# A change to a kernel

A Trainium2 kernel in raw Bass. Each change is traced through the code before it is run; then its result is given, and at the end why.

## The inputs

From the reference program:

~~~python
D_MODEL = 1024
BATCH = 1
SEQ = 512
DEPTH = 2
D_MIX = D_MODEL
D_SGU = D_MIX // 2
SGU_GROUPS = 4
SGU_GROUP_DIM = D_SGU // SGU_GROUPS
CHUNK = 128
D_ATTN = D_MIX - D_SGU
N_HEADS = 4
HEAD_DIM = D_ATTN // N_HEADS // 2
V_HEAD_DIM = 2 * HEAD_DIM
ROT_DIM = HEAD_DIM // 4
ROPE_THETA = 500000.0
Q_BLOCK = 128
D_FF = 2816
CONV_WIDTH = 3
EPS = 1e-6
D_IN = 2 * D_SGU + 3 * D_ATTN
_first_inputs = first_inputs
_narrow_inputs = first_inputs
DEPTH_2 = 1
D_RNN = D_MODEL // 2
RNN_BLOCKS = 8
RNN_BLOCK = D_RNN // RNN_BLOCKS
CONV_WIDTH_2 = 4
LRU_C = 8.0
N_HEADS_2 = 8
HEAD_DIM_2 = 64
N_KV = 2
REP = N_HEADS_2 // N_KV
D_ATT = N_HEADS_2 * HEAD_DIM_2
CMP_LEN = 32
CMP_STRIDE = 16
CMP_HIDDEN = 256
SLC_BLOCK = 64
SLC_TOPK = 16
WINDOW = 512
Q_BLOCK_2 = 64
D_FF_2 = 4 * D_MODEL
NEG = -1e30
FORCED = 1e4
_drawn_inputs = setup_inputs
def setup_inputs(seed=0):
    out = dict(first_inputs(seed))
    for name, value in second_inputs(seed + 1).items():
        if name != "x":
            out[name + "_2"] = value
    return out
def setup_inputs(seed=0):
    import zlib
    import numpy as np
    out = dict(_drawn_inputs(seed))
    spreads = {}
    factors = {'ada_b_2': 4.934,
     'conv_b_2': 7.848,
     'lru_ba_2': 64.0,
     'lru_bx_2': 24.291,
     'cmp_pos_k_2': 8.0,
     'cmp_pos_v_2': 3.628,
     'norm_rnn_out_2': 4.921,
     'norm_att_out_2': 4.714,
     'post_norm_mix_2': 3.405,
     'pre_norm_mlp_2': 3.27,
     'post_norm_mlp_2': 3.619}
    for name, (base, spread) in spreads.items():
        noise = np.random.default_rng([zlib.crc32(name.encode()), seed]).standard_normal(out[name].shape)
        drawn = base * np.exp(spread * noise) if base else spread * noise
        out[name] = __import__('jax').numpy.asarray(drawn.astype(out[name].dtype))
    for name, factor in factors.items():
        out[name] = (out[name] * factor).astype(out[name].dtype)
    return out
~~~

## The kernel

This version passes the check below. Parts that the changes do not touch are left out, as marked.

~~~python
from contextlib import ExitStack
import numpy as np
import concourse.bass as bass
from concourse import mybir
F32 = mybir.dt.float32
F32R = mybir.dt.float32r
I32 = mybir.dt.int32
ALU = mybir.AluOpType
ACT = mybir.ActivationFunctionType
AX = mybir.AxisListType
P = 128
S = 512
NT = S // P
D = 1024
DT = D // P
DEPTH = 2
HALF = D // 2
HT = HALF // P
HEADS = 4
# ... lines 20 to 23 left out
EPS = 1e-6
# ... lines 25 to 28 left out
ROT = 16
# ... lines 30 to 32 left out
LOOK = 3
LO_PARTS = 4
ADA_AT = (4, 5, 6, 8, 10, 11, 12, 13)
SLOPES = [2.0 ** (-8.0 * (h + 1) / HEADS2) for h in range(HEADS2)]
# ... lines 37 to 46 left out
ADA_T = 6 * DT
ADA_W = ADA_T * P // 2
FT = 2 * FF // P
# ... lines 50 to 56 left out
def constants():
    ident = np.eye(P, dtype=np.float32)
    half = ROT // 2
# ... lines 60 to 75 left out
    spread = np.stack([0.125 / np.array(SLOPES[e::2], np.float32) for e in range(2)])
    spread = np.repeat(spread, P // 2, axis=0).astype(np.float32)
    return np.concatenate([ident, rot.T, causal, alibi, alibi_c, invf, seen, slopes, spread], axis=1)
C_ID, C_ROT, C_CAUSAL, C_ALIBI = 0, P, 2 * P, 2 * P + S
# ... lines 80 to 83 left out
C_QSCALE = C_SLOPE + HEADS2
# ... lines 85 to 87 left out
        self.kind, self.quarters, self.g0 = kind, quarters, g0
# ... lines 89 to 94 left out
def plan():
    order, g = {}, 0
    def add(name, kind, quarters):
        nonlocal g
        order[name] = Stripe(kind, quarters, g)
        order[name].index = len(order) - 1
        g += quarters
    for l in range(DEPTH):
        for name, kind in (("vs", "T"), ("u", "F"), ("va", "T")):
# ... lines 104 to 109 left out
        for j in range(1, FG):
            add(("up", l, j), "U", 4)
# ... lines 112 to 114 left out
    add(("kvs",), "F", 4)
    add(("cmp", 0), "C", 4)
    add(("kw",), "W", 3)
# ... lines 118 to 125 stand in the diff
        add(("ff2", j - 1), "D4", 4)
    add(("ff2", FG2 - 1), "D4", 4)
    mixed = {"kvs": ("kvs",), "cmp0": ("cmp", 0), "kw": ("kw",), "cmp1": ("cmp", 1), "g_rnn": ("g_rnn",)}
    first = order["kvs",].g0
    for i, (name, q) in enumerate(MIXED):
# ... lines 131 to 133 left out
def raw_quarter(kind, raw, q):
    if kind == "F":
        return raw[:, :].rearrange("p (k c) -> p k c", k=DT)[:, :, q * P:(q + 1) * P]
    if kind == "Q":
        c = (q % 2) * 256 + (q // 2) * P
        return raw[:, :].rearrange("p (k c) -> p k c", k=DT)[:, :, c:c + P]
    if kind == "W":
        w = (P, P, 24)[q]
        return raw[:, 0:DT * 280].rearrange("p (k c) -> p k c", k=DT)[:, :, q * P:q * P + w]
    if kind in ("T", "C"):
        return raw[:, q * 1024:(q + 1) * 1024]
# ... lines 145 to 150 stand in the diff
    if kind in ("F", "U", "Q"):
        return part[:, slot, :].rearrange("p (k c) -> p k c", k=DT)
    if kind == "W":
        w = (P, P, 24)[q]
# ... lines 155 to 160 stand in the diff
    def __init__(self):
        self.n, self.f, self.use = [0] * 8, [0] * 8, {}
    def take(self, key, bank, quarter=None, counted=True):
        self.use[key] = (bank, self.n[bank], self.f[bank], quarter)
        self.n[bank] += 1
        if quarter is None and counted:
            self.f[bank] += 1
    def turned(self, key, bank):
        self.use[key] = (bank, self.n[bank], self.f[bank], None)
        self.f[bank] += 1
# ... lines 171 to 184 left out
def beside_units():
    beside, ready = {}, {}
    def add(tile, steps):
        k = 0
        for n, count in steps:
            beside[n] = (tile, k, count)
            k += count
        assert k == (DT if tile[0] == "q2" else HT)
        ready[n + 1] = tile
# ... lines 194 to 205 left out
UNITS = attention_units()
NU = len(UNITS)
PV_BEFORE = [sum(1 for x in UNITS[:v] if x[1] != "c") for v in range(NU + 1)]
def bank_plan(st):
# ... lines 210 to 214 left out
    def norm(e, bank=7):
        b.take(("norm", e), 3 if e == ("final",) else bank, counted=False)
        b.take(("rstd", e), bank)
        if e == ("final",):
            b.take(("rstd", ("mix2",)), 5)
# ... lines 220 to 302 left out
    b.take(("q2", 0), 6, st["q2",].g0)
    b.take(("norm", ("rnn",)), 7, counted=False)
# ... lines 305 to 312 stand in the diff
                b.take(("S2", n, m), 2 * (n % 2) + m)
        if 0 <= n - 2 < NU:
            for m in range(2):
                b.turned(("T2", n - 2, m), 4 + m)
        u = n - 3
# ... lines 318 to 329 stand in the diff
        b.n[4 + t] += 2 * FG2
    for m in range(DT):
        b.take(("yT", m), m % 4)
    b.take(("norm", ("post_mlp",)), 4, counted=False)
    return b
def norm_plan():
    out, sq, adds, sums = {}, 0, 0, 0
    def add(e, k):
        nonlocal sq, adds, sums
        out[e] = (len(out), sq, k, adds, sums)
        sums += HEADS if e[0] == "sub" else 1
        sq += k
        if e not in RING:
            adds += k - sums_of(e)
    for l in range(DEPTH):
# ... lines 345 to 357 stand in the diff
        for name, n in (("sgu", HT), ("sub", HEADS), ("act", 2 * FG)):
            out[(name, l)] = k
            k += n
    for name, n in (("mix2", DT), ("cmp", 2), ("rnn", HT), ("att", HT), ("mlp", DT), ("act2", 4 * FG2)):
# ... lines 362 to 365 left out
def build(nc, a):
    STR = plan()
    BK = bank_plan(STR)
    NRM = norm_plan()
    SPL = split_plan()
    stripes = list(STR.values())
    by_quarter = sorted(((st, q) for st in stripes for q in range(st.quarters)), key=lambda x: x[0].at[x[1]])
    with ExitStack() as ctx:
        def sb(name, shape, dt=F32, where=ctx):
            return where.enter_context(nc.sbuf_tensor(name, shape, dt))
        def sem(name):
            return ctx.enter_context(nc.semaphore(name))
        rt = sb("rt", [P, HEADS * NT])
        rstd = sb("rstd", [P, HEADS * NT + 1])
        ms = sb("ms", [P, 2 * NT])
        cpar = sb("cpar", [P, 17])
        small = sb("small", [P, 48])
        fgw = sb("fgw", [P, DT, 2])
        sb("to_tiles", [P, 88])
        raw = [sb(f"raw{i}", [P, 4096]) for i in range(2)]
        w_hi = sb("w_hi", [P, 4, 1024], F32R)
# ... lines 387 to 390 left out
        n_hi = sb("n_hi", [P, DT, S], F32R)
        n_lo = sb("n_lo", [P, DT, S], F32R)
        zb = sb("zb", [P, 4096])
        zc = sb("zc", [P, 2048])
        with ExitStack() as part:
            za = sb("za", [P, 4096], F32, part)
        x_hi = sb("x_hi", [P, 4, S], F32R)
        x_lo = sb("x_lo", [P, 4, S], F32R)
        zy = sb("zy", [P, 4096])
        with ExitStack() as part:
            tb = sb("tb", [P, 3, S], F32, part)
        cb_hi = sb("cb_hi", [P, 16, 64], F32R)
        sb("rest_of_tb", [P, S])
        sq = sb("sq", [P, 2, S])
        ss = sb("ss", [P, 2, S])
        blkw = sb("blkw", [P, 2, HT, P])
        with ExitStack() as part:
            rotF = sb("rotF", [P, 2, S], F32, part)
        cb_lo = sb("cb_lo", [P, 16, 64], F32R)
        zd = sb("zd", [P, 3328])
        cw2 = [sb(f"cw2_{i}", [P, 2, P]) for i in range(2)]
        ones = sb("ones", [P, P])
# ... lines 413 to 416 left out
        banks = ctx.enter_context(nc.psum_tensor("ps", [P, 8 * S], F32))
        ps = [banks[:, i * S:(i + 1) * S] for i in range(8)]
        full = [sem(f"full{i}") for i in range(8)]
        free = [sem(f"free{i}") for i in range(8)]
        landed = [sem(f"landed{i}") for i in range(2)]
        whi_ready, wlo_ready = sem("whi_ready"), sem("wlo_ready")
        quarter_done = sem("quarter_done")
# ... lines 424 to 434 left out
        h_set = sem("h_set")
# ... lines 436 to 438 left out
        rawhi_ready, rawlo_ready = sem("rawhi_ready"), sem("rawlo_ready")
        u_scaled, up_scaled = sem("u_scaled"), sem("up_scaled")
        val_ready, hi_ready, lo_ready = sem("val_ready"), sem("hi_ready"), sem("lo_ready")
        dve_seq = sem("dve_seq")
        act_seq = sem("act_seq")
        vss_ready, vroot_ready, vn_ready, qk_ready = (sem("vss_ready"), sem("vroot_ready"), sem("vn_ready"),
                                                      sem("qk_ready"))
        max_ready, exp_ready, probs_ready, pv_done = (sem("max_ready"), sem("exp_ready"), sem("probs_ready"),
                                                      sem("pv_done"))
        conv_begun, conv_tap, silu_done, par_ready = (sem("conv_begun"), sem("conv_tap"), sem("silu_done"),
                                                      sem("par_ready"))
        xr_begun, gate_set, decay_ready, rootm_ready, rnn_ready, gr_ready = (
            sem("xr_begun"), sem("gate_set"), sem("decay_ready"), sem("rootm_ready"), sem("rnn_ready"),
            sem("gr_ready"))
        sp_abs, sp_ready = sem("sp_abs"), sem("sp_ready")
        sub_root, sub_rstd = sem("sub_root"), sem("sub_rstd")
        y_zero, y_sent = sem("y_zero"), sem("y_sent")
# ... lines 456 to 461 stand in the diff
                e.wait_ge(full[b], f + 1)
            else:
                e.wait_ge(quarter_done, quarter + 1)
            return ps[b]
        def emptied(e, key):
            b, n = BK[key][:2]
            e.wait_ge(free[b], n + 1)
        def freed(key):
            return free[BK[key][0]]
        def tiles(buf, k=4):
            return buf.rearrange("p (t s) -> p t s", t=k)
        ident = const[:, C_ID:C_ID + P]
# ... lines 474 to 512 left out
        mod = more[:, 0:ADA_T]
        gs1, gs2, pg1, pg2 = (more[:, 48 + 8 * i:56 + 8 * i] for i in range(4))
# ... lines 515 to 527 left out
        ghid = tiles(zd[:, 2624:2752], 2)
        hidden = zd[:, 1152:1408]
        rn = [zy[:, i * 512:(i + 1) * 512] for i in range(8)]
        decays, inputs = rn[0:4], rn[4:8]
        roots = [zc[:, 0:512], zd[:, 1408:1920], zd[:, 1920:2432], zd[:, 2752:3264]]
        rb = [zc[:, i * 512:(i + 1) * 512] for i in range(4)]
# ... lines 534 to 539 stand in the diff
        def landed_value(st):
            return 32 * (st.index // 2 + 1)
        def row_view(name):
# ... lines 543 to 550 left out
        def _(sp):
            def room(name):
                i = STR[name].index
                if i >= 2:
                    old = stripes[i - 2]
                    sp.wait_ge(whi_ready, old.end())
# ... lines 557 to 561 left out
            def load_f(name, w):
                slot = room(name)
# ... lines 564 to 566 left out
            def load_qk(l, i):
                slot = room(("qk", l, i))
# ... lines 569 to 571 left out
            def load_out(name, l, k0):
                slot = room((name, l))
# ... lines 574 to 667 left out
            for name, k0 in (("out2r", 0), ("out2", HT)):
                slot = room((name,))
# ... lines 670 to 700 left out
        def _(pool):
            pool.memset(ones[:, :], 1.0).then_inc(ones_set, 1)
            pool.memset(eps, EPS).then_inc(ones_set, 1)
# ... lines 704 to 706 left out
            def lo(g, value, used):
                st, q = by_quarter[g]
                if used is not None:
                    pool.wait_ge(quarter_done, used)
                pool.wait_ge(whi_ready, value)
                parts = (split_quarter(st.kind, w_lo, g % 4, q), raw_quarter(st.kind, raw[st.index % 2], q),
# ... lines 713 to 725 stand in the diff
                        pool.affine_select(out=sguw, in_=sguw, compare_op=ALU.is_ge, fill=0.0, base=0,
                                           pattern=[[0, DEPTH * 4], [-1, P]], channel_multiplier=1)\
# ... lines 728 to 735 left out
        def _(act):
# ... lines 737 to 739 left out
            def hi(g, landed_at, used):
                st, q = by_quarter[g]
# ... lines 742 to 749 left out
            def ensure(upto):
                for g in range(ahead[0], min(upto, len(by_quarter))):
                    first = [first_in[g], 16] if g < 2 else [landed[0], 32]
                    hi(g, first if g < 3 else landed_value(by_quarter[g][0]), g - 3 if g >= 4 else None)
                ahead[0] = max(ahead[0], min(upto, len(by_quarter)))
            def square(e, i, src, ready, scale=1.0):
                _, _, _, adds, sums = NRM[e]
                act.wait_ge(*ready)
                if i < sums_of(e):
                    used = sums + max(i - 1, 0)
                    if used >= 1:
                        act.wait_ge(sums_ready, used)
                    dst = ss[:, i % 2, :]
                else:
                    n = adds + i - sums_of(e)
                    if n >= 2:
                        act.wait_ge(sq_used, n - 1)
                    dst = sq[:, n % 2, :]
                act.activation(dst, src, ACT.Square, scale=scale).then_inc(sq_ready, 1)
            def ring_square(e, f, src, ready):
                act.wait_ge(*ready)
                if f >= 4:
                    act.wait_ge(ring_used, RING[e] + f - 3)
                act.activation(ring[f % 4], src, ACT.Square).then_inc(sq_ready, 1)
# ... lines 774 to 776 left out
            def root(e, width):
                num, sums = NRM[e][0], NRM[e][4]
                n = NT * HEADS if e[0] == "sub" else NT
                b = BK["norm", e][0]
                act.wait_ge(sums_ready, sums + n // NT)
                if num >= 1:
                    act.wait_ge(rstd_ready, num)
                act.activation(rt[:, 0:n], ps[b][:, 0:n], ACT.Sqrt, bias=eps, scale=1.0 / width)\
                    .then_inc(free[b], 1)
            def split_hi(k, src, dst):
                act.wait_ge(val_ready, k + 1)
                act.activation(dst, src, ACT.Copy).then_inc(hi_ready, 1)
            def split_tiles(name, count, at, shift=None):
                for f in range(count):
                    k = SPL[name] + f
                    if shift is None:
                        split_hi(k, tb[:, k % 3, :], n_hi[:, at + f, :])
                    else:
                        act.wait_ge(val_ready, k + 1)
                        act.activation(n_hi[:, at + f, :], tb[:, k % 3, :], ACT.Identity, bias=shift(f))\
                            .then_inc(hi_ready, 1)
# ... lines 798 to 1095 left out
            def turned_out(v):
                _, br, i = UNITS[v]
# ... lines 1098 to 1108 left out
            for n in range(NU + 4):
# ... lines 1110 to 1119 left out
                if n < NU:
                    hp, br, i = UNITS[n]
                    act.wait_ge(max_ready, 32 + n + 1)
                    for m in range(2):
                        slope = SLOPES[2 * hp + m]
                        if br == "c":
                            sc = scores2[n % 3][:, 0, 124 * m:124 * m + 124]
                            act.activation(sc, sc, ACT.Exp, scale=slope).then_inc(exp_ready, 1)
                        else:
                            sc = scores2[n % 3][:, m, 0:(i + 1) * P]
                            c = 2 * (n % 2) + m
                            act.activation(sc, sc, ACT.Exp, bias=nmx[:, c:c + 1], scale=slope,
                                           accum_out=lsum[:, c:c + 1]).then_inc(exp_ready, 1)
                if 0 <= n - 2 < NU and UNITS[n - 2][1] == "c":
                    turned_out(n - 2)
                if n >= 12 and (n - 12) % 9 == 0:
# ... lines 1136 to 1159 stand in the diff
                if not first:
                    act.wait_ge(lo_ready, SPL["act2",] + 4 * j)
                for t in range(4):
                    run_ahead(t)
                    act.wait_ge(quarter_done, STR["ff1", 0].g0 + t + 1 if first else gq + t + 1 + 8 * (j - 1))
                    act.activation(rb[t], ps[t][:, :], ACT.Relu).then_inc(free[t], 1)
                if last:
                    run_ahead(4)
                    run_ahead(5)
                    act.wait_ge(quarter_done, gq + 4 + 8 * (j - 1))
# ... lines 1170 to 1203 left out
        def _(dve):
            chain = [0]
            def link(ins):
                chain[0] += 1
                ins.then_inc(dve_seq, 1)
                dve.wait_ge(dve_seq, chain[0])
            def add_square(e, i):
                _, sq0, _, adds, _ = NRM[e]
                k = sums_of(e)
                if i < k:
                    return
                n = adds + i - k
                dve.wait_ge(sq_ready, sq0 + i + 1)
                if i >= 2 * k:
                    dve.wait_ge(sq_used, n + 1 - k)
                c = i % k
                dve.tensor_tensor(ss[:, c, :], ss[:, c, :], sq[:, n % 2, :], ALU.add).then_inc(sq_used, 1)
            def norm_rstd(e):
                emptied(dve, ("norm", e))
                dve.reciprocal(rstd[:, 0:NT], rt[:, 0:NT]).then_inc(rstd_ready, 1)
                return filled(dve, ("rstd", e))[:, :]
            def rstd_read(e):
                b = BK["rstd", e][0]
                dve.tensor_copy(rstd[:, HEADS * NT:HEADS * NT + 1], ps[b][:, S - 1:S]).then_inc(free[b], 1)
            def split_lo(k, src, hi_, lo_):
                dve.wait_ge(hi_ready, k + 1)
                dve.tensor_tensor(lo_, src, hi_, ALU.subtract).then_inc(lo_ready, 1)
# ... lines 1231 to 1235 left out
                dve.tensor_copy(factor, norm_rstd(e)).then_inc(freed(("rstd", e)), 1)
                emptied(dve, ("rstd", e))
            def norm_split(e, name, count, src, gain, at, shift=None):
                factors = norm_rstd(e) if e != ("mix2",) else filled(dve, ("rstd", e))[:, :]
                def lo_(f):
                    k = SPL[name] + f
                    hi_ = n_hi.bitcast(F32)[:, at + f, :]
                    if shift is None:
                        split_lo(k, tb[:, k % 3, :], hi_, n_lo[:, at + f, :])
                    else:
                        dve.wait_ge(hi_ready, k + 1)
                        dve.scalar_tensor_tensor(n_lo[:, at + f, :], tb[:, k % 3, :], shift(f), hi_,
                                                 ALU.add, ALU.subtract).then_inc(lo_ready, 1)
                for f in range(count):
                    k = SPL[name] + f
                    t = tb[:, k % 3, :]
                    if k >= 3:
                        dve.wait_ge(lo_ready, k - 2)
                    dve.scalar_tensor_tensor(t, src(f), gain(f), factors, ALU.mult, ALU.mult).then_inc(val_ready, 1)
                    if f >= 1:
                        lo_(f - 1)
                rstd_read(e)
                lo_(count - 1)
# ... lines 1259 to 1267 left out
            def angles():
                dve.wait_ge(lam_in, 16 * 8)
                for i in range(2):
                    ins = dve.tensor_tensor(lamp[:, 2 * i:2 * i + 2, :], lamv[:, 4 * i:4 * i + 2, :],
# ... lines 1272 to 1346 left out
            for l in range(DEPTH):
# ... lines 1348 to 1439 left out
                            dve.tensor_tensor_reduce(scores[n % 2][:, m, 0:w], filled(dve, ("S", l, n, m))[:, 0:w],
                                                     causal[:, S - w:S], 1.0, LOWEST, ALU.add, ALU.max,
                                                     mxs[:, c:c + 1]).then_inc(freed(("S", l, n, m)), 1)
# ... lines 1443 to 1553 left out
                def ada_step(k):
# ... lines 1555 to 1558 left out
                    else:
                        dve.wait_ge(ada_used, DT * l + k)
                        ins = dve.scalar_tensor_tensor(ada_sum, ada_w, cpar[:, 16:17], ada_sum, ALU.mult, ALU.add)
# ... lines 1562 to 1603 left out
            for t in range(HT):
                dve.wait_ge(xr_begun, t + 1)
                b = filled(dve, ("x_rnn", t))
                for back in (1, 2, 3):
                    ins = dve.scalar_tensor_tensor(xc[:, t, back:S], b[:, 0:S - back],
# ... lines 1609 to 1649 left out
            for n in range(NU + 4):
# ... lines 1651 to 1654 left out
                    dve.tensor_copy(factor, filled(dve, ("rstd", ("rnn",)))[:, :]).then_inc(freed(("rstd", ("rnn",))), 1)
# ... lines 1656 to 1717 left out
                if 0 <= v < NU and v % 9 == 8:
                    hp = v // 9
                    dve.wait_ge(pv_done, 32 + PV_BEFORE[v + 1])
                    dve.tensor_copy(oT[:, hp, :], ps[6][:, :]).then_inc(freed(("O2", hp)), 1)
                    emptied(dve, ("O2", hp))
                if n >= 13 and (n - 13) % 9 == 0:
# ... lines 1724 to 1749 stand in the diff
            gq = STR["ff1", 1].g0
            def square_steps(j):
                for t in range(4):
                    dve.wait_ge(free[t], n0[t] + j + 1)
                    dve.tensor_tensor(rb[t], rb[t], rb[t], ALU.mult).then_inc(val_ready, 1)
            def ff2_steps(quarter, after=None, tiles_=range(DT)):
                for m in tiles_:
                    if after is not None and m == DT - 2:
                        dve.wait_ge(tile6_done, 2)
                    else:
                        dve.wait_ge(quarter_done, quarter + m // 2 + 1)
                    dve.tensor_tensor(y[:, m, :], y[:, m, :], ps[4 + m % 4][:, :], ALU.add)\
                        .then_inc(free[4 + m % 4], 1)
# ... lines 1763 to 1780 left out
            ff2_steps(gq + 8 * (FG2 - 1), ("post_mlp",))
# ... lines 1782 to 1787 left out
            for t in range(NT):
                for j in range(2):
                    part = out_rows[:, t, j * S:(j + 1) * S]
# ... lines 1791 to 1793 left out
        def _(pe):
            def bank(key):
                b, n = BK[key][:2]
                if n:
                    pe.wait_ge(free[b], n)
                return ps[b]
            def quarter(g):
                pe.wait_ge(whi_ready, g + 1)
                pe.wait_ge(wlo_ready, g + 1)
                return w_hi[:, g % 4, :], w_lo[:, g % 4, :]
            def product(out, l_hi, l_lo, r_hi, r_lo, start, stop):
                pe.matmul(out, l_hi, r_hi, start=start, stop=False)
                pe.matmul(out, l_hi, r_lo, start=False, stop=False)
                return pe.matmul(out, l_lo, r_hi, start=False, stop=stop)
# ... lines 1808 to 1818 left out
            def ring_sums(e, fs, weights):
                out = ps[BK["norm", e][0]]
                width = weights(0).shape[1]
                for f in fs:
                    if f == 0:
                        bank(("norm", e))
                    pe.wait_ge(sq_ready, NRM[e][1] + f + 1)
                    for t in range(NT):
                        last = pe.matmul(out[:, t * width:(t + 1) * width], ring[f % 4][:, t * P:(t + 1) * P], weights(f),
                                         start=(f == 0 and t == 0), stop=(f == DT - 1 and t == NT - 1))
                    last.then_inc(ring_used if f < DT - 1 else sums_ready, 1)
            def spread(e, c0=0, norm=None):
                pe.wait_ge(rstd_ready, NRM[norm or e][0] + 1)
                out = bank(("rstd", e))
                for t in range(NT):
                    last = pe.transpose(out[:, t * P:(t + 1) * P], rstd[:, c0 + t:c0 + t + 1].to_broadcast([P, P]), ident)
                last.then_inc(full[BK["rstd", e][0]], 1)
            def norm_sum(e):
                norm_sums(e)
                spread(e)
# ... lines 1839 to 1939 left out
            for l in range(DEPTH):
# ... lines 1941 to 2064 left out
                parts = [quarter(g0), quarter(g0 + 1)]
                outs = [bank(("outa", l, m)) for m in range(4)]
                for k in range(HT):
                    pe.wait_ge(lo_ready, SPL["sub", l] + k + 1)
                    for m in range(4):
                        wh, wl = parts[m // 2]
# ... lines 2071 to 2073 left out
                        if k == HT - 1:
                            last.then_inc(quarter_done if m % 2 else full[BK["outa", l, m][0]], 1)
                    if k == 0:
                        head_sums(HEADS - 1)
                    if k == 1:
                        pe.wait_ge(rstd_ready, NRM["sub", l][0] + 1)
                        spread_head(HEADS - 1)
# ... lines 2081 to 2087 stand in the diff
                        pe.wait_ge(wlo_ready, g + t + 1 + turn)
                        pe.wait_ge(free[t], n0[t] + j)
                    def one(t, k):
                        wh, wl = w_hi[:, (g + t) % 4, :], w_lo[:, (g + t) % 4, :]
                        last = product(ps[t][:, :], wh[:, k * P:(k + 1) * P], wl[:, k * P:(k + 1) * P],
                                       n_hi[:, k, :], n_lo[:, k, :], k == 0, k == DT - 1)
                        if k == DT - 1:
                            last.then_inc(quarter_done, 1)
                    if split is not None:
                        ready(0)
                        ready(1)
                        for k in range(DT):
# ... lines 2100 to 2105 stand in the diff
                        for k in range(DT):
                            pe.wait_ge(rawlo_ready, RAW[raw] + k + 1)
                            one(0, k)
                            one(1, k)
                            if k == 5:
                                norm_sums(raw)
# ... lines 2112 to 2117 left out
                def down(g, j, turn, kn, split, beside=None, x_h=x_hi, x_l=x_lo, slot=0):
                    pe.wait_ge(lo_ready, split + kn * j + kn)
                    for q in range(4):
                        pe.wait_ge(whi_ready, g + q + 1 + turn)
                        pe.wait_ge(wlo_ready, g + q + 1 + turn)
                        wh, wl = w_hi[:, (g + q) % 4, :], w_lo[:, (g + q) % 4, :]
# ... lines 2124 to 2236 left out
            def query_products(t, first, count):
                wh, wl = quarter(STR["q2",].g0 + t)
                if first == 0:
                    bank(("q2", t))
                out = ps[BK["q2", t][0]]
                for k in range(first, first + count):
                    last = product(out[:, :], wh[:, k * P:(k + 1) * P], wl[:, k * P:(k + 1) * P],
# ... lines 2244 to 2260 stand in the diff
            norm_sums(("rnn",))
            query_products(0, 7, 1)
            block_results(1)
            def beside_products(n):
                if n not in BESIDE:
                    return
                (name, t), first, count = BESIDE[n]
                if name == "q2":
                    query_products(t, first, count)
# ... lines 2270 to 2276 stand in the diff
                if n == 0:
                    beside_products(n)
# ... lines 2279 to 2321 left out
                if 0 <= v < NU and UNITS[v][1] != "c":
# ... lines 2323 to 2334 left out
                    for kt in range(i + 1):
                        for m in range(2):
                            last = pe.matmul(outs[m], v2[0 if br == "s" else 1][:, kt, 64 * g:64 * g + 64],
# ... lines 2338 to 2368 stand in the diff
            up(gq, FG2 - 1)
            down(gq + 4, FG2 - 2, 8 * (FG2 - 2), 4, SPL["act2",])
            def rows_of_y(first, end):
                for m in range(first, end):
                    pe.wait_ge(y_scaled, m + 1)
                    to_rows(("yT", m), y[:, m, :])
# ... lines 2375 to 2400 left out
~~~

## The check

Each version is built for the chip and then run in the instruction-level simulator with its race detector on. The run must end, and the outputs must be finite and agree with the reference within bounds. A version can fail by a data race, a semaphore race, a deadlock, NaN or inf, wrong values, a read of memory that it has not written, or a refusal by the build. The simulator fills memory that was never written with NaN and refuses most reads of bytes that still belong to an earlier tile.

## Change 1, to the kernel above

~~~diff
--- before.py
+++ after.py
@@ -118,8 +118,8 @@
     add(("cmp", 1), "C", 4)
     add(("g_rnn",), "F", 4)
     add(("q2",), "F", 4)
-    add(("out2r",), "D4", 4)
-    add(("out2",), "D4", 4)
+    add(("out2r",), "H", 4)
+    add(("out2",), "H", 4)
     add(("ff1", 0), "F", 4)
     for j in range(1, FG2):
         add(("ff1", j), "F", 4)
@@ -145,6 +145,9 @@
     if kind == "U":
         v = raw[:, :].rearrange("p (h k c) -> p h k c", h=2, k=DT)
         return v[:, q % 2, :, (q // 2) * P:(q // 2 + 1) * P]
+    if kind == "H":
+        v = raw[:, :].rearrange("p (k c) -> p k c", k=4)
+        return v[:, 2 * (q % 2):2 * (q % 2) + 2, (q // 2) * S:(q // 2 + 1) * S]
     k = int(kind[1])
     return raw[:, 0:k * D].rearrange("p (k c) -> p k c", k=k)[:, :, q * 256:(q + 1) * 256]
 def split_quarter(kind, part, slot, q):
@@ -155,6 +158,8 @@
         return part[:, slot, 0:DT * w].rearrange("p (k c) -> p k c", k=DT)
     if kind in ("T", "C"):
         return part[:, slot, :]
+    if kind == "H":
+        return part[:, slot, :].rearrange("p (k c) -> p k c", k=2)
     k = int(kind[1])
     return part[:, slot, 0:k * 256].rearrange("p (k c) -> p k c", k=k)
 class Banks:
@@ -305,8 +310,8 @@
     b.take(("rstd", ("rnn",)), 6)
     for t in range(1, 4):
         b.take(("q2", t), 7, st["q2",].g0 + t)
-    for m in range(DT):
-        b.take(("out2r", m), 7, st["out2r",].g0 + m // 2 if m % 2 else None)
+    for i in range(2 * NT):
+        b.take(("out2r", i), 7, st["out2r",].g0 + 2 * (i // NT) + 1 if i % NT == NT - 1 else None)
     for n in range(NU + 4):
         if n < NU:
             for m in range(2):
@@ -318,12 +323,16 @@
         if 0 <= u < NU and u % 9 == 1:
             b.take(("O2", u // 9), 6, counted=False)
     norm(("att",), 6)
-    for m in range(DT):
-        b.take(("out2", m), m % 6, st["out2",].g0 + m // 2 if m % 2 else None)
-    norm(("post_mix",))
-    for f in range(DT):
-        b.take(("hT", f), f % 4)
-    norm(("mlp",), 6)
+    for half in range(2):
+        b.take(("pg1_row", half), half)
+    for t in range(NT):
+        b.take(("out2", 0, t), t, st["out2",].g0 + 1 if t == NT - 1 else None)
+    for f, k in enumerate((4, 5, 7, 4, 5, 7, 4, 5)):
+        b.take(("hT", f), k)
+    for t, k in enumerate((6, 7, 4, 5)):
+        b.take(("out2", 1, t), k, st["out2",].g0 + 3 if t == NT - 1 else None)
+    for f, k in enumerate((6, 7, 4, 2, 3, 5, 7, 4)):
+        b.turned(("hN", f), k)
     b.ffn2 = list(b.n)
     for t in range(4):
         b.n[t] += FG2
@@ -345,13 +354,13 @@
         add(("attn", l), DT)
         add(("sub", l), HEADS)
         add(("ffn", l), DT)
-    for e, k in ((("final",), DT), (("rnn",), HT), (("att",), HT), (("post_mix",), DT),
-                 (("mlp",), DT), (("post_mlp",), DT)):
+    for e, k in ((("final",), DT), (("rnn",), HT), (("att",), HT), (("post_mlp",), DT)):
         add(e, k)
     return out
 def sums_of(e):
     return HEADS if e[0] == "sub" else 1
-RING = {("final",): 0, ("mlp",): DT - 1}
+RING = {("final",): 0}
+GAINED = [(0, 0), (1, 0), (2, 0), (0, 1), (3, 0), (1, 1), (2, 1), (3, 1)]
 def split_plan():
     out, k = {}, 0
     for l in range(DEPTH):
@@ -456,6 +465,9 @@
         y_scaled, out_set = sem("y_scaled"), sem("out_set")
         turn_out = sem("turn_out")
         tile6_done = sem("tile6_done")
+        y_squared, y_eps, y_root, y_gained = sem("y_squared"), sem("y_eps"), sem("y_root"), sem("y_gained")
+        rows_set, h_squared, h_eps, h_root = sem("rows_set"), sem("h_squared"), sem("h_eps"), sem("h_root")
+        diag_ready = sem("diag_ready")
         def filled(e, key):
             b, _, f, quarter = BK[key]
             if quarter is None:
@@ -534,6 +546,12 @@
         y = tiles(zy[:, :], DT)
         y_rnn = [n_f32[:, m // HT, HT + m % HT, :] for m in range(DT)]
         out_rows = tiles(zb[:, :])
+        y_token = [[zy[:, t * D + half * S:t * D + half * S + S] for half in range(2)] for t in range(NT)]
+        y_gain = [[za[:, t * D + half * S:t * D + half * S + S] for half in range(2)] for t in range(NT)]
+        pg1_row = [rotF[:, half, :] for half in range(2)]
+        ysum, hsum = tiles(small[:, 12:20], 2), tiles(small[:, 20:28], 2)
+        diag = tiles(ss[:, 0, :])
+        squared = [sq[:, 0, :], sq[:, 1, :]] + [zd[:, i * S:(i + 1) * S] for i in range(6)]
         y_rows = tiles(raw[(STR["ff2", FG2 - 1].index + 1) % 2][:, :])
         def ffn_h(l, f):
             return free[4 + f % 4], BK.ffn[l][4 + f % 4] + 2 * (FG - 1) + f // 4 + 1
@@ -713,13 +731,26 @@
                          split_quarter(st.kind, w_hi.bitcast(F32), g % 4, q))
                 n = parts[0].shape[1]
                 count = min(n, LO_PARTS)
-                for i in range(count):
-                    c = slice(i * n // count, (i + 1) * n // count)
-                    last = pool.tensor_tensor(parts[0][:, c], parts[1][:, c], parts[2][:, c], ALU.subtract)
+                for i in range(LO_PARTS if st.kind == "H" else count):
+                    if st.kind == "H":
+                        c = (i // 2, slice(i % 2 * 256, i % 2 * 256 + 256))
+                        part = [v[:, c[0], c[1]] for v in parts]
+                    else:
+                        c = slice(i * n // count, (i + 1) * n // count)
+                        part = [v[:, c] for v in parts]
+                    last = pool.tensor_tensor(part[0], part[1], part[2], ALU.subtract)
                 last.then_inc(wlo_ready, 1)
+            def row_gains():
+                for half in range(2):
+                    emptied(pool, ("pg1_row", half))
+                for t, half in GAINED:
+                    emptied(pool, ("out2", half, t))
+                    pool.tensor_tensor(y_gain[t][half], y_token[t][half], pg1_row[half], ALU.mult).then_inc(y_gained, 1)
             done = 0
             for first, groups in [(STR["up", l, 1].g0, FG) for l in range(DEPTH)] + [(STR["ff1", 1].g0, FG2)]:
                 for g in range(done, first):
+                    if g == STR["ff1", 0].g0:
+                        row_gains()
                     lo(g, g + 1, g - 3 if g >= 4 else None)
                     if g == 3:
                         pool.wait_ge(sguw_in, 16)
@@ -1136,24 +1167,65 @@
                     f = (n - 12) // 9
                     square(("att",), f, oT[:, f, :], (freed(("O2", f)), BK["O2", f][1] + 1))
             rnn_part(DT - 2)
+            for half in range(2):
+                act.activation(pg1_row[half], filled(act, ("pg1_row", half))[:, :], ACT.Copy)\
+                    .then_inc(freed(("pg1_row", half)), 1)
             root(("att",), HALF)
             rnn_part(DT - 1)
-            split_tiles(("att",), HT, 0)
-            for m in range(DT):
-                ensure(STR["out2",].g0 + m // 2 + LOOK + 1)
-                square(("post_mix",), m, y[:, m, :], (freed(("out2", m)), BK["out2", m][1] + 1))
-            root(("post_mix",), D)
-            ensure(STR["ff1", 0].g0 + 4)
             def to_rows(rows_, key, f):
                 act.activation(rows_[:, :, f * P:(f + 1) * P], tiles(filled(act, key)), ACT.Copy).then_inc(freed(key), 1)
+            for f in range(HT):
+                k = SPL["att",] + f
+                split_hi(k, tb[:, k % 3, :], n_hi[:, f, :])
+                if f == 1:
+                    ensure(STR["out2",].g0 + 4)
+                if f:
+                    to_rows(out_rows, ("hT", f - 1), f - 1)
+            for f in range(HT - 1, DT):
+                to_rows(out_rows, ("hT", f), f)
+            def y_square(t, half):
+                emptied(act, ("out2", half, t))
+                act.activation(squared[NT * half + t], y_token[t][half], ACT.Square, scale=D ** -0.5,
+                               accum_out=ysum[:, half, t:t + 1]).then_inc(y_squared, 1)
+            def y_rows_root(t):
+                act.wait_ge(y_eps, 1)
+                act.wait_ge(y_squared, NT + t + 1)
+                act.activation(rt[:, t:t + 1], ysum[:, 1, t:t + 1], ACT.Sqrt, bias=ms[:, t:t + 1]).then_inc(y_root, 1)
+            def h_squares(t):
+                for half in range(2):
+                    act.wait_ge(rows_set, 2 * t + half + 1)
+                    act.activation(squared[2 * t + half], out_rows[:, t, half * S:half * S + S], ACT.Square, scale=D ** -0.5,
+                                   accum_out=hsum[:, half, t:t + 1]).then_inc(h_squared, 1)
+                act.wait_ge(h_eps, t + 1)
+                act.wait_ge(h_squared, 2 * t + 2)
+                act.activation(rt[:, NT + t:NT + t + 1], hsum[:, 1, t:t + 1], ACT.Sqrt, bias=ms[:, NT + t:NT + t + 1])\
+                    .then_inc(h_root, 1)
+            for t in range(NT):
+                y_square(t, 0)
+            ensure(STR["ff1", 0].g0 + 1)
+            y_square(0, 1)
+            y_rows_root(0)
+            ensure(STR["ff1", 0].g0 + 2)
+            y_square(1, 1)
+            y_rows_root(1)
+            h_squares(0)
+            y_square(2, 1)
+            y_rows_root(2)
+            h_squares(1)
+            y_square(3, 1)
+            y_rows_root(3)
+            h_squares(2)
+            h_squares(3)
             for f in range(DT):
-                ring_square(("mlp",), f, h[:, f, :], (h_set, DT + f + 1))
-                if f >= 2:
-                    to_rows(out_rows, ("hT", f - 2), f - 2)
-            root(("mlp",), D)
-            for f in range(DT - 2, DT):
-                to_rows(out_rows, ("hT", f), f)
-            split_tiles(("mlp",), DT, 0, lambda f: mod[:, 24 + f:25 + f])
+                k = SPL["mlp",] + f
+                shift, gain = mod[:, 24 + f:25 + f], gs2[:, f:f + 1]
+                b = filled(act, ("hN", f))
+                act.activation(n_hi[:, f, :], b[:, :], ACT.Identity, bias=shift, scale=gain).then_inc(hi_ready, 1)
+                if f:
+                    act.wait_ge(lo_ready, k - 2)
+                    act.activation(tb[:, k % 3, :], b[:, :], ACT.Identity, bias=shift, scale=gain).then_inc(val_ready, 1)
+                if f in (1, 3):
+                    ensure(STR["ff1", 0].g0 + 3 + f // 2)
             n0 = BK.ffn2
             gq = STR["ff1", 1].g0
             def ff1_steps(j, first, run_ahead, last=False):
@@ -1724,26 +1796,52 @@
                     add_square(("att",), (n - 13) // 9)
             add_square(("att",), HT - 1)
             norm_split(("att",), ("att",), HT, lambda f: oT[:, f, :], lambda f: col("norm_att_out_2", f), 0)
-            for m in range(DT):
-                emptied(dve, ("out2r", m))
-                dve.tensor_tensor(y[:, m, :], y_rnn[m], filled(dve, ("out2", m))[:, :], ALU.add)\
-                    .then_inc(freed(("out2", m)), 1)
-                if m:
-                    add_square(("post_mix",), m - 1)
-            add_square(("post_mix",), DT - 1)
-            for m in range(4, DT):
-                emptied(dve, ("out2", m))
-            def add_normed(e, gain):
-                factors = norm_rstd(e)
-                for f in range(DT):
-                    link(dve.scalar_tensor_tensor(y[:, f, :], y[:, f, :], gain[:, f:f + 1], factors,
-                                                  ALU.mult, ALU.mult))
-                    dve.tensor_tensor(h[:, f, :], h[:, f, :], y[:, f, :], ALU.add).then_inc(h_set, 1)
-                rstd_read(e)
-            add_normed(("post_mix",), pg1)
-            dve.wait_ge(h_set, 2 * DT)
-            norm_split(("mlp",), ("mlp",), DT, lambda f: h[:, f, :], lambda f: gs2[:, f:f + 1], 0,
-                       lambda f: mod[:, 24 + f:25 + f])
+            def y_add(t, half):
+                emptied(dve, ("out2r", half * NT + t))
+                dve.tensor_tensor(y_token[t][half], y_rnn[half * NT + t], filled(dve, ("out2", half, t))[:, :], ALU.add)\
+                    .then_inc(freed(("out2", half, t)), 1)
+            def new_rows(t):
+                dve.wait_ge(y_root, t + 1)
+                link(dve.reciprocal(rstd[:, t:t + 1], rt[:, t:t + 1]))
+                for half in range(2):
+                    if t == 0:
+                        for f in range(HT * half, HT * half + HT):
+                            emptied(dve, ("hT", f))
+                    dve.wait_ge(y_gained, GAINED.index((t, half)) + 1)
+                    part = out_rows[:, t, half * S:half * S + S]
+                    dve.scalar_tensor_tensor(part, y_gain[t][half], rstd[:, t:t + 1], part, ALU.mult, ALU.add)\
+                        .then_inc(rows_set, 1)
+                dve.wait_ge(h_squared, 2 * t + 1)
+                dve.tensor_scalar(ms[:, NT + t:NT + t + 1], hsum[:, 0, t:t + 1], EPS, None, ALU.add).then_inc(h_eps, 1)
+            def row_factor(t):
+                dve.wait_ge(h_root, t + 1)
+                link(dve.reciprocal(rstd[:, NT + t:NT + t + 1], rt[:, NT + t:NT + t + 1]))
+                dve.tensor_scalar(diag[:, t, :], ident, rstd[:, NT + t:NT + t + 1], None, ALU.mult)\
+                    .then_inc(diag_ready, 1)
+            for t in range(NT):
+                y_add(t, 0)
+            y_add(0, 1)
+            dve.wait_ge(y_squared, NT)
+            dve.tensor_scalar(ms[:, 0:NT], ysum[:, 0, :], EPS, None, ALU.add).then_inc(y_eps, 1)
+            y_add(1, 1)
+            new_rows(0)
+            y_add(2, 1)
+            new_rows(1)
+            row_factor(0)
+            y_add(3, 1)
+            new_rows(2)
+            row_factor(1)
+            new_rows(3)
+            row_factor(2)
+            row_factor(3)
+            for f in range(DT):
+                k = SPL["mlp",] + f
+                if f == 0:
+                    dve.wait_ge(lo_ready, k - 2)
+                    dve.tensor_scalar(tb[:, k % 3, :], filled(dve, ("hN", f))[:, :], gs2[:, f:f + 1],
+                                      mod[:, 24 + f:25 + f], ALU.mult, ALU.add).then_inc(val_ready, 1)
+                dve.wait_ge(val_ready, k + 1)
+                split_lo(k, tb[:, k % 3, :], n_hi.bitcast(F32)[:, f, :], n_lo[:, f, :])
             dve.memset(zy[:, :], 0.0).then_inc(y_zero, 1)
             dve.wait_ge(y_zero, 1)
             n0 = BK.ffn2
@@ -2081,7 +2179,7 @@
                 for m in range(4, DT):
                     out_tile("outa", m, n_hi[:, HT:DT, :], n_lo[:, HT:DT, :])
                 n0 = BK.ffn[l]
-                def up(g, j, split=None, raw=None):
+                def up(g, j, split=None, raw=None, beside=None):
                     turn = 8 * (j - 1) if split is None and raw is None else 0
                     def ready(t):
                         pe.wait_ge(whi_ready, g + t + 1 + turn)
@@ -2100,6 +2198,8 @@
                             pe.wait_ge(lo_ready, split + k + 1)
                             one(0, k)
                             one(1, k)
+                            if beside is not None:
+                                beside(k)
                     if raw is not None:
                         ready(0)
                         ready(1)
@@ -2244,17 +2344,31 @@
                                    n_hi[:, k, :], n_lo[:, k, :], k == 0, k == DT - 1)
                 if first + count == DT:
                     last.then_inc(quarter_done, 1)
-            def out_products(name, m, first, count):
-                wh, wl = quarter(STR[name,].g0 + m // 2)
+            def row_products(name, key, half, t, first, count):
                 if first == 0:
-                    bank((name, m))
-                out = ps[BK[name, m][0]]
+                    bank(key)
+                out = ps[BK[key][0]]
                 for k in range(first, first + count):
-                    c = k * 256 + m % 2 * P
-                    last = product(out[:, :], wh[:, c:c + P], wl[:, c:c + P], n_hi[:, k, :], n_lo[:, k, :],
-                                   k == 0, k == HT - 1)
+                    wh, wl = quarter(STR[name,].g0 + 2 * half + k // 2)
+                    c = k % 2 * S
+                    last = product(out[:, :], n_hi[:, k, t * P:(t + 1) * P], n_lo[:, k, t * P:(t + 1) * P],
+                                   wh[:, c:c + S], wl[:, c:c + S], k == 0, k == HT - 1)
                 if first + count == HT:
-                    last.then_inc(quarter_done if m % 2 else full[BK[name, m][0]], 1)
+                    if t == NT - 1:
+                        last.then_inc(quarter_done, 2)
+                    else:
+                        last.then_inc(full[BK[key][0]], 1)
+            def to_rows(key, src):
+                out = bank(key)
+                for t in range(NT):
+                    last = pe.transpose(out[:, t * P:(t + 1) * P], src[:, t * P:(t + 1) * P], ident)
+                last.then_inc(full[BK[key][0]], 1)
+            def gain_row(half):
+                out = bank(("pg1_row", half))
+                for i in range(4):
+                    f = 4 * half + i
+                    last = pe.transpose(out[:, i * P:(i + 1) * P], pg1[:, f:f + 1].to_broadcast([P, P]), ident)
+                last.then_inc(full[BK["pg1_row", half][0]], 1)
             query_products(0, 0, 3)
             block_turn(1)
             query_products(0, 3, 4)
@@ -2270,7 +2384,7 @@
                     return
                 if t == 0 and first == 0:
                     pe.wait_ge(lo_ready, SPL["rnn",] + HT)
-                out_products("out2r", t, first, count)
+                row_products("out2r", ("out2r", t), t // NT, t % NT, first, count)
             for key in (("kvs", 2), ("kw",), ("vsel", "rows"), ("vwin", "rows"), ("cout", 0)):
                 emptied(pe, key)
             for n in range(NU + 4):
@@ -2338,31 +2452,54 @@
                                              pT2[PV_BEFORE[v] % 2][:, m, kt * P:(kt + 1) * P],
                                              start=False, stop=(br == "w" and kt == i))
                     last.then_inc(pv_done, 1)
-            out_products("out2r", DT - 2, 0, HT)
+            def rnn_products(i):
+                row_products("out2r", ("out2r", i), i // NT, i % NT, 0, HT)
+            def h_rows(f):
+                to_rows(("hT", f), h[:, f, :])
+            for half in range(2):
+                gain_row(half)
+            rnn_products(DT - 2)
             norm_sums(("att",))
-            out_products("out2r", DT - 1, 0, HT)
+            rnn_products(DT - 1)
             spread(("att",))
+            pe.wait_ge(h_set, DT)
+            for f in range(HT - 1):
+                h_rows(f)
             for k in range(HT):
                 pe.wait_ge(lo_ready, SPL["att",] + k + 1)
-                for m in range(HT):
-                    out_products("out2", m, k, 1)
-            for m in range(HT, DT):
-                out_products("out2", m, 0, HT)
-            norm_sum(("post_mix",))
-            def to_rows(key, src):
-                out = bank(key)
                 for t in range(NT):
-                    last = pe.transpose(out[:, t * P:(t + 1) * P], src[:, t * P:(t + 1) * P], ident)
-                last.then_inc(full[BK[key][0]], 1)
-            for f in range(DT):
-                ring_sums(("mlp",), range(f, f + 1), lambda f: ones[:, 0:1])
-                if f:
-                    to_rows(("hT", f - 1), h[:, f - 1, :])
-            to_rows(("hT", DT - 1), h[:, DT - 1, :])
-            spread(("mlp",))
+                    row_products("out2", ("out2", 0, t), 0, t, k, 1)
+                h_rows(HT - 1 + k)
+            row_products("out2", ("out2", 1, 0), 1, 0, 0, HT)
+            h_rows(DT - 1)
+            for t in range(1, NT):
+                row_products("out2", ("out2", 1, t), 1, t, 0, HT)
+            def scaled_columns(t, f):
+                out = bank(("hN", f)) if t == 0 else ps[BK["hN", f][0]]
+                last = pe.matmul(out[:, t * P:(t + 1) * P], out_rows[:, t, f * P:(f + 1) * P], diag[:, t, :],
+                                 start=True, stop=True)
+                if t == NT - 1:
+                    last.then_inc(full[BK["hN", f][0]], 1)
+            def streamed_first(count):
+                g = STR["ff1", 0].g0
+                pe.wait_ge(whi_ready, g + 1)
+                pe.wait_ge(free[0], BK.ffn2[0])
+                for _ in range(count):
+                    pe.matmul(ps[0][:, :], w_hi[:, g % 4, 0:P], w_hi[:, g % 4, 0:S], start=True, stop=True)
+            streamed_first(8)
+            for t in range(NT):
+                if t == NT - 1:
+                    streamed_first(4)
+                pe.wait_ge(diag_ready, t + 1)
+                for f in range(DT - 2):
+                    scaled_columns(t, f)
+            def last_columns(k):
+                if k in (1, 2):
+                    for t in range(NT):
+                        scaled_columns(t, DT - 3 + k)
             n0 = BK.ffn2
             gq = STR["ff1", 1].g0
-            up(STR["ff1", 0].g0, 0, SPL["mlp",])
+            up(STR["ff1", 0].g0, 0, SPL["mlp",], beside=last_columns)
             with pe.Fori(1, FG2 - 1) as j:
                 up(gq, j)
                 down(gq + 4, j - 1, 8 * (j - 1), 4, SPL["act2",])
~~~

### Trace

1. The hunks, in the diff's order.
   - `plan`: `out2r` and `out2` become kind "H". `raw_quarter` and `split_quarter` get 2 x 512 views.
   - `bank_plan`: `out2r` is keyed 0..7 on bank 7. `pg1_row` takes banks 0 and 1, `out2` takes 0..3 then 6,7,4,5, and `hT` takes 4,5,7,4,5,7,4,5. `hN` is `turned` on 6,7,4,2,3,5,7,4.
   - `norm_plan`: `post_mix` and `mlp` leave the norms, and `mlp` leaves `RING`. `GAINED` is new.
   - Semaphores: `y_squared`, `y_eps`, `y_root`, `y_gained`, `rows_set`, `h_squared`, `h_eps`, `h_root`, `diag_ready`.
   - Views: `y_token` on zy, `y_gain` on za, `pg1_row` on rotF, sums in small, `diag` on ss, `squared` on sq and zd.
   - Pool: H splitting and `row_gains`.
   - ACT: gain rows, early `to_rows`, row squares and roots, and `hN` evacuation that increments `hi_ready` and `val_ready`.
   - DVE: `y_add`, `new_rows`, `row_factor`, one `val_ready` increment, and the low parts.
   - PE: `row_products`, `gain_row`, `streamed_first`, `scaled_columns`, and the `beside` hook.

2. H quarters. For q=0 and q=1, `raw_quarter` gives k pairs 0:2 and 2:4 of columns 0:512. For q=2 and q=3 it gives the same pairs of columns 512:1024. `row_products` reads quarter `2*half + k//2` at column `k%2*512`. The Pool splits i=0..3 as (0, 0:256), (0, 256:512), (1, 0:256), (1, 256:512), which covers all 1024 elements. The layout agrees.

3. Quarter counts. `last.then_inc(quarter_done, 2)` fires at t=3. The plan gives that key quarter `g0+2*half+1`, so `filled` waits for `g0+2*half+2`, which agrees. Could ACT ask earlier for the intermediate value and stop? For `out2`, `ensure(out2.g0+4)` needs only `quarter_done >= out2.g0`. `ensure(ff1.g0+1)` needs out2.g0+1 and comes after the half-0 squares. The ensures around `rnn_part` are in omitted lines, so that part stays open.

4. Banks 4, 5 and 7. PE issues hT0..2 on 4,5,7, then hT3..6 on 4,5,7,4, `out2`(1,0) on 6, hT7 on 5, then `out2`(1,1..3) on 7,4,5. Per bank this matches the plan. `turned` raises only the full count, and nobody frees an `hN` bank. Can hN6 then overwrite hN1 in bank 7 while ACT still reads it? `last_columns(1)` runs after `pe.wait_ge(lo_ready, split + k + 1)` with k=1. The low part of f=1 follows both ACT reads through `hi_ready` and `val_ready`. The same holds for f=7 after f=2 in bank 4. `ready(2)` and `ready(3)` come after all eight low parts, hence after the reads of hN3 and hN4. This closes as long as those semaphore waits mean what they say, which step 9 examines.

5. Matmuls. `scaled_columns` uses four `start=True` writes to disjoint columns of one bank. The Trainium skill's PSUM page says the flag clears bits and not data, and nothing accumulates here. The product is `out_rows.T @ diag`, the scaled hidden state, [128,128], with both operands float32. `streamed_first` waits for `whi_ready` and `free[0]`. Its output is overwritten by `one(0, 0)` with start, on the same engine.

6. Row statistics. With scale D^-0.5 the two halves sum to the mean square. `ms` receives the first half plus EPS, and the root adds the second half. The reuse of `squared` was tested: h_squares(0) writes slots 0,1 after `y_squared >= 6`, and h_squares(3) writes slots 6,7 after y_squared >= 8. Both follow their earlier writers. `ysum` and `hsum` use small[:,12:28]; the other names in small are in omitted lines.

7. Mutual waits. `new_rows(0)` needs `y_root` 1 and y_gained 4, since (0,1) has index 3. ACT then runs h_squares(0) on `rows_set` 1 and 2 and `h_eps` 1, and DVE gives h_eps after `h_squared >= 1`. y_add(2,1) follows. `new_rows(1)` needs h_squared 3, which ACT reaches after y_square(2,1), whose y_add is already issued. y_add(3,1) then precedes `new_rows(2)`, which needs h_squared 5. No cycle appears. Pool's `row_gains` stands before `lo(ff1.g0)`, and the `out2` low parts are already made by then.

8. Aliased memory. `y_gain` fills 4096 columns of za, which x_hi and x_lo share. Its last DVE read precedes `diag_ready`, and through it every x_hi write of the feed-forward. `diag` on ss is written after the att sums have been consumed, since the `out2` products depend on that norm. `out_rows` is now written beside the att split. Whether oT or h lies in zb is in omitted lines.

9. The `hN` split. Let k0 = `SPL["mlp",]`; the preceding splits end with att, so `val_ready` and `lo_ready` are k0 when they are finished. DVE at f=0 issues `dve.tensor_scalar(tb[:, k % 3, :], ...).then_inc(val_ready, 1)` and then `dve.wait_ge(val_ready, k + 1)`, a wait for k0+1.
   ACT at f=0 makes only n_hi[0]. At f=1 it waits for full of bank 7 and `act.wait_ge(lo_ready, k - 2)`, which is k0-1 and already met. It then writes tb[(k0+1)%3] and also increments `val_ready`.
   Does anything put ACT's f=1 increment after DVE's f=0 increment? `filled(act, ("hN", 1))` is signalled by PE, which waits for `diag_ready` and never for `val_ready`. ACT's f=1 `hi_ready` comes from itself. At f=2 the wait is `lo_ready >= k0`, also met. Only f=3, with lo_ready >= k0+1, is tied to DVE's f=0 work. So two ACT increments are unordered with the DVE increment.

10. Consequence. The wait for k0+1 can be met by ACT's f=1 increment while DVE's own `tensor_scalar` is unfinished. `split_lo(k0, ...)` then waits only for `hi_ready >= k0+1`, ACT's f=0 result, and reads tb[k0%3]. The Trainium skill's VectorE page says that DRAIN does not make a same-engine read-after-write safe, so this wait is the needed protection. The wait for k0+2 at f=1 has the same weakness: ACT's f=1 and f=2 increments can meet it without DVE's, although DVE's own order softens that case. In the passing code DVE alone makes `val_ready` increments in `norm_split`. Here one counter gains two unordered producers.

11. Would timing hide it? ACT performs two activations before its f=1 value, while DVE performs one instruction for f=0, so DVE usually counts first and the values may be right. That is timing and not an ordering, and a detector that judges by order would still object. The other new semaphores each have one producer: `y_eps`, `rows_set`, `h_eps` and `diag_ready` on DVE, `y_squared`, `y_root`, `h_squared` and `h_root` on ACT, and `y_gained` on Pool.

12. Weighing. Layout, banks, row arithmetic and the printed handshakes close. The open points rest on omitted lines. The fault in the printed code is the shared `val_ready` at the start of the mlp split, where the wait for k0+1 can be satisfied by either engine. The forecast is a semaphore race there, with a data race on tb as its second face.

Verdict before the run: it fails with a semaphore race (chance of passing: 27 in 100).

### Result

The version failed with a data race.

~~~text
PsumBankConflict: PSUM bank conflict (core 0): Activation READ(ps) and the earlier DVE READ(ps) both use PSUM bank 6, partitions 0-31, and nothing orders them: the earlier instruction is DVE instruction #1628 and engine Activation is only synchronized with DVE instructions through #1627.
Prior Instruction I-6186 : DVE TensorScalarPtr wait:S[full6]>=26 out=[dt.float32@tb_set:[[1536, 128], [1, 512]]] in=[dt.float32@ps_set+3072:[[4096, 128], [1, 512]], dt.float32@more_set+56:[[144, 128], [1, 1]], dt.float32@more_set+24:[[144, 128], [1, 1]]] op0=AluOpType.mult reverse0=False op1=AluOpType.add reverse1=False apply_transpose=False is_tensor_scalar_addr=False is_scalar_tensor_tensor=False is_tensor_tensor_scan=False negate_second_output=False  update:S[val_ready]++1
Current Instruction I-3075 : ACT Activation wait:S[full6]>=26 out=[dt.float32r@n_hi_set:[[4096, 128], [1, 512]]] in=[dt.float32@ps_set+3072:[[4096, 128], [1, 512]], dt.float32@more_set+24:[[144, 128], [1, 1]], dt.float32@more_set+56:[[144, 128], [1, 1]], 0] func=ActivationFunctionType.Identity  update:S[hi_ready]++1
~~~

## Trying a fix

DVE instruction #1628 is the f=0 `tensor_scalar`, which reads PSUM bank 6 and increments `val_ready`. ACT is ordered with DVE only through #1627, and its f=0 activation into `n_hi` reads the same bank. `hN` 0 is planned on bank 6, and both readers wait only for `full6` >= 26, so PE releases them together. The change added two engines reading one bank; two reads also collide. Step 9 found that ACT's f=1 increment is unordered with DVE's first one, but missed this pair. A repair that keeps both reads must order them, and this one also puts DVE's increment before all of ACT's. An ACT wait for `val_ready` >= k+1 at f=0 supplies both; a DVE wait on `hi_ready` would leave the counter race. For f >= 1 only ACT reads the bank.

~~~diff
--- before.py
+++ after.py
@@ -1220,4 +1220,6 @@
                 k = SPL["mlp",] + f
                 shift, gain = mod[:, 24 + f:25 + f], gs2[:, f:f + 1]
+                if f == 0:
+                    act.wait_ge(val_ready, k + 1)
                 b = filled(act, ("hN", f))
                 act.activation(n_hi[:, f, :], b[:, :], ACT.Identity, bias=shift, scale=gain).then_inc(hi_ready, 1)
~~~

DVE's read of bank 6 now completes before ACT's first read, and every ACT increment of `val_ready` follows DVE's. The DVE waits for k0+1 and k0+2 then count the intended producers. No cycle arises: DVE reaches its f=0 instruction from `h_root` increments that ACT issues earlier, and that instruction needs nothing from ACT's split. Bank totals do not change. The remaining risk is a fault the first one hid, chiefly aliasing of zb, zd or small in left-out lines. Chance of passing: 76 in 100.

The patched version passed the check.

The pass shows that an order between the two reads of `hN` 0 removes the reported conflict; the patched version was not run on a chip. It is a cure. It orders ACT's f=0 activation, and so those that ACT issues after it, behind DVE's f=0 instruction. That the same wait also closes the `val_ready` race follows from the code: no run reported that race or tested it alone.

## Why change 1 failed

The deciding rule is in the Trainium skill's PSUM page: two engines may not access one bank and quadrant at once, two reads included.

Before the change, `norm_split` kept the engines apart: DVE alone read the factors from PSUM and wrote `tb`, and ACT read `tb` from SBUF after `val_ready`.

A chip would be exposed too. The PSUM page measured ScalarE-read against VectorE-read on one bank and quadrant as `PSUM_COLLISION`, with wrong data in colliding reads. Their actual overlap on a chip was not run.

The trace in hindsight. Step 4 stopped short. It asked about bank reuse by PE, "Can hN6 then overwrite hN1 in bank 7 while ACT still reads it?", and never listed the readers of `hN` 0. The printed `filled(act, ("hN", f))` and `filled(dve, ("hN", f))` at f=0 show two.

Step 9 quoted the faulty DVE instruction but shortened its source to dots and asked only about the order on `val_ready`. Its observation holds for the failing version, where the wait for k0+1 has two possible producers. That is a second fault, not the one reported, and whether the checker would have named it was not run. In the patched version ACT's f=1 increment comes after DVE's f=0 increment, which the wait counts, so it is safe.

Step 10 is right that the wait for k0+2 can be met without DVE's increment: in the failing version ACT's f=2 increment is ordered after neither that wait nor DVE's f=0 increment. The value read there is not exposed by it, however. At f=1 `split_lo` reads `tb[(k0+1)%3]`, which ACT wrote, and any two increments that meet k0+2 include ACT's f=1 increment, because ACT makes its f=1 increment before its f=2 one. So "the same weakness" holds for the counter and not for `tb`. Step 12 turns the gap of step 4 into a false statement when it says that the banks close.

To carry over. When a change lets two engines access one PSUM bank, list every access by bank and quadrant, and require an order between accesses of different engines to the same bank and quadrant, even when both only read; a shared `full` count releases them together.
